# A change to a kernel

A Trainium2 kernel in raw Bass. Each change is traced through the code before it is run; then its result is given, and at the end why.

## The inputs

From the reference program:

~~~python
D_MODEL = 1024
BATCH = 1
SEQ = 512
DEPTH = 2
GRID_W = 64
CTX_LEN = 256
N_MIXERS = 2
N_FNET_LAYERS = (DEPTH + 1) // 2
N_RWKV_LAYERS = DEPTH // 2
N_VRES_LAYERS = N_RWKV_LAYERS - 1
FNET_GROUPS = 4
FNET_GROUP_DIM = D_MODEL // FNET_GROUPS
HEAD_SIZE = 64
N_HEADS = D_MODEL // HEAD_SIZE
D_DECAY_LORA = 64
D_AAA_LORA = 64
D_MV_LORA = 32
D_GATE_LORA = 128
N_DIRS = 2
N_EXPERTS = 16
D_EXPERT = 1024
CAPACITY_FACTOR = 2
NORM_EPS = 1e-6
LNX_EPS = 64e-5
CHUNK = 128
D_MIX = D_MODEL
GMLP_HEADS = 4
GMLP_HEAD_DIM = 64
GMLP_W = GMLP_HEADS * GMLP_HEAD_DIM
SSD_HEADS = 6
SSD_HEAD_DIM = 64
SSD_W = SSD_HEADS * SSD_HEAD_DIM
SSD_GROUPS = 2
SSD_STATE = 64
SSD_CONV = 4
SSD_XBC = SSD_W + 2 * SSD_GROUPS * SSD_STATE
MLA_HEADS = 6
MLA_NOPE = 64
MLA_ROPE = 32
MLA_V = 64
MLA_W = MLA_HEADS * MLA_V
MLA_Q_RANK = 384
MLA_KV_RANK = 256
ROPE_BASE = 10000.0
D_FF = 4 * D_MODEL
EPS = 1e-6
IN_WIDTHS = (2 * GMLP_W, SSD_W, SSD_XBC, SSD_HEADS, MLA_Q_RANK, MLA_KV_RANK, MLA_ROPE)
def setup_inputs(seed=0):
    out = dict(first_inputs(seed))
    for name, value in second_inputs(seed + 1).items():
        if name != "x":
            out[name + "_2"] = value
    return out
def setup_inputs(seed=0):
    import zlib
    import numpy as np
    out = dict(_drawn_inputs(seed))
    spreads = {}
    factors = {'ada_b': 3.055,
     'fnet_bo': 8.0,
     'rw_w1': 3.51,
     'rw_w2': 3.481,
     'rw_lnx_b': 8.0,
     'gmlp_v_norm_g_2': 8.0,
     'gmlp_b_s_2': 8.0,
     'ssd_conv_b_2': 2.832,
     'ssd_norm_g_2': 4.084,
     'mla_q_norm_g_2': 8.0,
     'mla_kv_norm_g_2': 8.0,
     'final_norm_g_2': 2.816}
    for name, (base, spread) in spreads.items():
        noise = np.random.default_rng([zlib.crc32(name.encode()), seed]).standard_normal(out[name].shape)
        drawn = base * np.exp(spread * noise) if base else spread * noise
        out[name] = __import__('jax').numpy.asarray(drawn.astype(out[name].dtype))
    for name, factor in factors.items():
        out[name] = (out[name] * factor).astype(out[name].dtype)
    return out
~~~

## The kernel

This version passes the check below. Parts that the changes do not touch are left out, as marked.

~~~python
import math
from contextlib import ExitStack
import numpy as np
import concourse.bass as bass
from concourse import mybir
F32 = mybir.dt.float32
F32R = mybir.dt.float32r
ALU = mybir.AluOpType
ACT = mybir.ActivationFunctionType
AX = mybir.AxisListType.X
P = 128
D = 1024
KT = D // P
TX, TC = 512, 256
TA = TX + TC
SEGS = ((0, TX), (TX, TC))
XSEG = ((0, TX),)
NE = 16
CAPX, CAPC = 2 * TX // NE, 2 * TC // NE
SLOT = 2048
NSLOT = 8
CH = 64
NCHX, NCHC = TX // CH, TC // CH
NCH = NCHX + NCHC
LEVELS = 6
STREAMS = ("kk", "kka0", "kka1", "kd0", "kd1", "lw0", "lw1", "v", "r", "g")
VEC_PARTS = {}
STOP = None
def vec_layout():
    off, at = 0, {}
# ... lines 31 to 35 left out
        at[name] = off
        off += n
    return at, off
VEC, NVEC = vec_layout()
def weight_plan(a):
    plan = []
    def cols(name, src, width=256):
# ... lines 43 to 103 left out
def build(nc, a, out, table):
    marks = {}
    ctx = ExitStack()
    with ctx:
        def sb(name, shape):
            return ctx.enter_context(nc.sbuf_tensor(name, shape, F32))
        def semaphore(name):
# ... lines 111 to 115 left out
        X, X_r = both("X", [P, KT, TA])
        H, H_r = both("H", [P, KT, TA])
        ring, ring_r = both("ring", [P, NSLOT, SLOT])
        vec = sb("vec", [P, NVEC])
        ident = sb("ident", [P, P])
        ones = sb("ones", [P, P])
        bones = sb("bones", [P, P])
        id64 = sb("id64", [P, 64])
        iota = sb("iota", [P, 64])
# ... lines 125 to 131 left out
        ps = ctx.enter_context(nc.psum_tensor("ps", [P, 8, 512], F32))
        dram = {s: nc.dram_tensor(f"st_{s}", (P, KT, TA), F32).ap() for s in STREAMS}
# ... lines 134 to 144 left out
        sems = {
            "T": semaphore("tensor_done"), "V": semaphore("vector_done"),
            "A": semaphore("scalar_done"), "G": semaphore("pool_done"),
            "const": semaphore("constants_loaded"), "out": semaphore("output_stored"),
        }
        for i in range(NSLOT):
            sems[f"slot{i}"] = semaphore(f"weight_slot_{i}_loaded")
        for i in range(5):
            sems[f"st{i}"] = semaphore(f"stage_tile_{i}_stored_by_pool")
            sems[f"sa{i}"] = semaphore(f"stage_tile_{i}_stored_by_scalar")
        for i in range(2):
            sems[f"ld{i}"] = semaphore(f"chunk_buffer_{i}_loaded")
        sems["aux"] = semaphore("stage_constants_loaded")
        tensor_done, vector_done, scalar_done, pool_done = (sems[e] for e in "TVAG")
        inputs_in, constants_in, output_out = sems["const"], sems["aux"], sems["out"]
        count = dict.fromkeys(sems, 0)
        waited = {}
        def did(e, ins, name=None, by=1):
            count[e] += by
            if name is not None:
                assert name not in marks, name
                marks[name] = (e, count[e])
        def at(step):
            e, v = table.get(step, ("T", 1)) if not table else table[step]
            return sems[e], v
        def later(eng, step):
            e, v = table.get(step, ("T", 1)) if not table else table[step]
            fresh = waited.get((eng.engine, e), 0) < v
            if fresh:
                waited[eng.engine, e] = v
            return fresh
        def own(eng, e):
            waited[eng.engine, e] = count[e]
            return sems[e], count[e]
        def phase(eng, e, name):
            marks[f"ph.{name}.{e}"] = (e, count[e])
            for other in "TVAG":
                if other != e and table and table[f"ph.{name}.{other}"][1] > 0:
                    if later(eng, f"ph.{name}.{other}"):
                        eng.wait_ge(*at(f"ph.{name}.{other}"))
        owner = [None] * 8
        nbank = [0]
        def bank(pe, key):
            b = nbank[0] % 8
            nbank[0] += 1
            if owner[b] is not None:
                if later(pe, "free." + owner[b]):
                    pe.wait_ge(*at("free." + owner[b]))
            owner[b] = key
            marks["bank." + key] = ("bank", b)
            return ps[:, b, :]
        def tile(eng, key):
            if later(eng, key):
                eng.wait_ge(*at(key))
            return ps[:, table["bank." + key][1] if table else 0, :]
        plan = weight_plan(a)
        place = {name: (i % NSLOT, src.shape if src is not None else None) for i, (name, src) in enumerate(plan)}
        def weight(pe, name, of=ring):
            if later(pe, "w." + name):
                pe.wait_ge(*at("w." + name))
            s, (rows, cols) = place[name]
# ... lines 206 to 239 stand in the diff
        NEXT = {"moe0": "n1", "post": "m1", "moe1": "fg", "wout0": "n30", "mlp0": "n21", "wout1": "n31", "mlp1": "end"}
        EARLY = list(NEXT.values()) if STOP is None else list(NEXT.values())[:-1]
        def residual_scalar(act, tag, segs, norm, tiles=range(KT)):
            w = sum(s[1] for s in segs)
            for m in tiles if norm in EARLY else ():
                if later(act, f"{tag}.x{m}"):
                    act.wait_ge(*at(f"{tag}.x{m}"))
                did(A_, act.activation(H[:, m, 0:w], X[:, m, 0:w], ACT.Square).then_inc(scalar_done, 1), f"{norm}.sq{m}")
        def norm_sum(dve, norm, k, w):
# ... lines 249 to 252 left out
            did(V, dve.tensor_tensor(H[:, 0, 0:w], H[:, 0, 0:w], H[:, k, 0:w], ALU.add).then_inc(vector_done, 1))
# ... lines 254 to 256 left out
        def norm_scalar(act, tag, segs, n, shift):
            w = sum(s[1] for s in segs)
            rs = small_rs
            for k in range(KT) if tag not in EARLY else ():
                did(A_, act.activation(H[:, k, 0:w], X[:, k, 0:w], ACT.Square).then_inc(scalar_done, 1), f"{tag}.sq{k}")
# ... lines 262 to 264 left out
            if shift:
                for k in range(KT):
                    if later(act, f"{tag}.g{k}"):
                        act.wait_ge(*at(f"{tag}.g{k}"))
                    for i, (s0, sn) in enumerate(segs):
# ... lines 270 to 272 left out
        def norm_tensor(pe, tag, segs):
            if later(pe, f"{tag}.sum"):
                pe.wait_ge(*at(f"{tag}.sum"))
            for s0, sn in segs:
                b = bank(pe, f"{tag}.ss{s0}")
                did(T_, pe.matmul(b[:, 0:sn], ones[:, :], H[:, 0, s0:s0 + sn], start=True, stop=True).then_inc(tensor_done, 1), f"{tag}.ss{s0}")
        def norm_vector(dve, tag, segs, gain, shift):
# ... lines 280 to 283 left out
            for step in [f"free.{tag}.ss{s0}" for s0, _ in segs]:
                if later(dve, step):
                    dve.wait_ge(*at(step))
# ... lines 287 to 324 left out
        def ada_vector(dve, i):
# ... lines 326 to 335 left out
            for n in range(2):
                sc = ada[:, 24 * n + 8:24 * n + 16, :]
                g = vec[:, VEC["norm_g"] + 16 * i + 8 * n:VEC["norm_g"] + 16 * i + 8 * n + 8]
                did(V, dve.scalar_tensor_tensor(gsc[:, n, :, :], sc, 1.0,
                                                g.unsqueeze(2).to_broadcast([P, KT, 2]), ALU.add, ALU.mult).then_inc(vector_done, 1), f"gsc{i}.{n}")
            dve.wait_ge(*own(dve, V))
        def part(dve, i, n):
            t = tile(dve, f"ada{i}.{n}")
            o = VEC["ada_b"] + 48 * i + 12 * n
            did(V, dve.tensor_tensor(ada[:, 12 * n:12 * n + 12, :], t[:, 0:24].rearrange("p (m c) -> p m c", c=2),
                                     vec[:, o:o + 12].unsqueeze(2).to_broadcast([P, 12, 2]), ALU.add).then_inc(vector_done, 1), f"free.ada{i}.{n}")
# ... lines 347 to 451 left out
        def experts_tensor(pe, i, gather, spread):
# ... lines 453 to 495 left out
            for e in range(NE):
                xs = XS((e // 4) % 2)
                def first(nm):
# ... lines 499 to 824 left out
        def rw_vector(dve):
# ... lines 826 to 872 left out
            for m in range(KT):
# ... lines 874 to 883 left out
                else:
                    if later(dve, "s.lw1.4"):
                        dve.wait_ge(*at("s.lw1.4"))
                    if later(dve, "s.lw1.5"):
                        dve.wait_ge(*at("s.lw1.5"))
                    if later(dve, "s.lw1.6"):
                        dve.wait_ge(*at("s.lw1.6"))
                    if later(dve, "s.lw1.7"):
                        dve.wait_ge(*at("s.lw1.7"))
# ... lines 893 to 901 left out
                did(V, dve.scalar_tensor_tensor(ST[0], KS[m % 2], col("kk", m), RN, ALU.mult, ALU.mult).then_inc(vector_done, 1))
# ... lines 903 to 910 left out
        def rw_scalar(act):
            def store_decay(n):
# ... lines 913 to 915 left out
                did(f"sa{n % 4}", act.dma_start(*stored(f"lw{d}", m, n % 4, TA)).then_inc(sems[f"sa{n % 4}"], 16), f"s.lw{d}.{m}", by=16)
            def store_keys(m):
                if later(act, f"kout.{m}"):
                    act.wait_ge(*at(f"kout.{m}"))
                for s, stream in enumerate(("kk", "kka0", "kka1", "kd0", "kd1")):
                    did(f"sa{s}", act.dma_start(*stored(stream, m, s, TA)).then_inc(sems[f"sa{s}"], 16), f"s.{stream}.{m}", by=16)
# ... lines 922 to 940 left out
            for m in range(KT):
# ... lines 942 to 944 left out
                for s0, sn in SEGS:
                    t = tile(act, f"k.{m}.{s0}")
                    did(A_, act.activation(KS[m % 2][:, s0:s0 + sn], t[:, 0:sn], ACT.Copy).then_inc(scalar_done, 1), f"free.k.{m}.{s0}")
                marks[f"ks.{m}"] = (A_, count[A_])
                act.wait_ge(*own(act, A_))
                if m:
                    for step in [f"kn.{m - 1}.{s0}" for s0, _ in SEGS]:
                        if later(act, step):
                            act.wait_ge(*at(step))
                did(A_, act.activation(SQ, KS[m % 2], ACT.Square, scale=col("kk", m)).then_inc(scalar_done, 1), f"ksq.{m}")
# ... lines 955 to 966 left out
            if later(act, f"s.kd1.{KT - 1}"):
                act.wait_ge(*at(f"s.kd1.{KT - 1}"))
            if later(act, f"s.kd0.{KT - 1}"):
                act.wait_ge(*at(f"s.kd0.{KT - 1}"))
            if later(act, f"s.kka1.{KT - 1}"):
                act.wait_ge(*at(f"s.kka1.{KT - 1}"))
            if later(act, f"s.kka0.{KT - 1}"):
                act.wait_ge(*at(f"s.kka0.{KT - 1}"))
            if later(act, f"s.kk.{KT - 1}"):
                act.wait_ge(*at(f"s.kk.{KT - 1}"))
            n = 0
            for tag in ("v", "r", "g"):
                if tag == "g":
                    lora("lg", 0, ACT.Sigmoid, XSEG)
                for m in range(KT):
# ... lines 982 to 985 left out
                    for s0, sn in SEGS if tag == "v" else XSEG:
                        t = tile(act, f"{tag}.{m}.{s0}")
                        did(A_, act.activation(ST[s][:, s0:s0 + sn], t[:, 0:sn], ACT.Copy).then_inc(scalar_done, 1), f"free.{tag}.{m}.{s0}")
                    marks[f"{tag}o.{m}"] = (A_, count[A_])
                    n += 1
        def rw_pool(pool):
            def store(stream, m, s, w, after):
                if later(pool, after):
                    pool.wait_ge(*at(after))
                did(f"st{s}", pool.dma_start(*stored(stream, m, s, w)).then_inc(sems[f"st{s}"], 16), f"s.{stream}.{m}", by=16)
# ... lines 996 to 1003 left out
            for s in range(4):
                pool.wait_ge(sems[f"st{s}"], count[f"st{s}"])
            for step in [f"s.{x}.{KT - 1}" for x in ("kk", "kka0", "kka1", "kd0", "kd1")]:
                if later(pool, step):
                    pool.wait_ge(*at(step))
        LD = H[:, :, :].rearrange("p k t -> p (k t)").rearrange("p (b s n) -> p b s n", b=2, s=6)
# ... lines 1010 to 1017 left out
        BK = [take_scr(KT, 2, CH) for _ in range(2)]
        AR = [[take_scr(KT, 2, CH) for _ in range(2)],
# ... lines 1020 to 1023 left out
        SC = [take_scr(NE, 128), held(0, 0, NE, 128)]
        NM4 = [take_scr(LEVELS * 8, CH), None]
        NM = [[NM4[0][:, 8 * l:8 * l + 8, :] for l in range(LEVELS)],
              [held(1 + l // 4, (l % 4) * 512, 8, CH) for l in range(LEVELS)]]
        XI, XT, GT, QB = ([take_scr(8, CH), held(3, 512 * n, 8, CH)] for n in range(4))
        BKT = [take_scr(NE, CH), held(2, 1024, NE, CH)]
        SV = [take_scr(NE, CH), held(4, 0, NE, CH)]
        ZS = [take_scr(8, CH) for _ in range(2)]
        MD = take_scr(2, 128)
        LM = take_scr(2, LEVELS * CH)
        RST = take_scr(512)
        PT = take_scr(4, 8)
        def units():
            for step in range(NCH):
                pair = []
                for d in range(2):
                    s = step - NCHC
                    if s < 0:
                        c = NCHX + (step if d == 0 else NCHC - 1 - step)
                    else:
                        c = s if d == 0 else NCHX - 1 - s
                    pair.append((2 * step + d, d, c, s >= 0, s < NCHX // 2))
                yield pair
        def rows(q):
            return slice(64 * q, 64 * q + 64)
        def odd(t, q):
            return t.rearrange("p (j q) c -> p j q c", q=2)[:, :, q, :]
        def pairs(t):
            return t[:, 0:256].rearrange("p (j c) -> p j c", c=CH)
        def chunk_streams(d, img):
# ... lines 1054 to 1084 stand in the diff
                    if later(act, f"til{u - 1}"):
                        act.wait_ge(*at(f"til{u - 1}"))
                if later(act, f"cs{u}"):
                    act.wait_ge(*at(f"cs{u}"))
                did(A_, act.activation(EM, EM, ACT.Exp).then_inc(scalar_done, 1))
                did(A_, act.activation(EN, CS, ACT.Exp, scale=-1.0).then_inc(scalar_done, 1))
                did(A_, act.activation(EP, CS, ACT.Exp).then_inc(scalar_done, 1), f"exps{u}")
            steps = list(units())
            did("sa0", act.dma_start(RST, a["rst"]).then_inc(sems["sa0"], 16), by=16)
            did("sa0", act.dma_start(MD[:, :, :], a["md"].rearrange("p (d c) -> p d c", d=2)).then_inc(sems["sa0"], 16), by=16)
            did("sa0", act.dma_start(LM[:, :, :], a["lm"].rearrange("p (d c) -> p d c", d=2)).then_inc(sems["sa0"], 16), "wkvc", by=16)
            for u, d, c, img, first in steps[0]:
                for n, s in chunk_streams(d, False):
                    did(f"sa{1 + d}", act.dma_start(LD[:, d, n, :].rearrange("p (k t) -> p k t", t=CH),
                                                dram[s][:, :, c * CH:c * CH + CH]).then_inc(sems[f"sa{1 + d}"], 16), by=16)
                marks[f"ld{u}"] = (f"sa{1 + d}", count[f"sa{1 + d}"])
            exps(*steps[0][0])
# ... lines 1102 to 1110 stand in the diff
                            t = tile(act, f"G{u}.{l}.{g}")
                            did(A_, act.activation(GT[d][:, 4 * g:4 * g + 4, :], pairs(t), ACT.Copy).then_inc(scalar_done, 1), f"free.G{u}.{l}.{g}")
                    if n + 1 < len(steps) and l >= 4:
                        exps(*steps[n + 1][l - 4])
                for u, d, c, img, first in pair:
                    for g in range(2):
                        t = tile(act, f"Q{u}.{g}")
                        did(A_, act.activation(QB[d][:, 4 * g:4 * g + 4, :], pairs(t), ACT.Copy).then_inc(scalar_done, 1), f"free.Q{u}.{g}")
                for u, d, c, img, first in pair:
                    for g in range(2):
                        t = pairs(tile(act, f"S{u}.{g}"))
                        for q in range(2):
                            did(A_, act.activation(odd(SV[d][rows(1 - q), 8 * g:8 * g + 8, :], q), t[rows(1 - q)], ACT.Copy).then_inc(scalar_done, 1))
                        marks[f"free.S{u}.{g}"] = (A_, count[A_])
        def wkv_vector(dve):
            did(V, dve.memset(ZS[0][:, :, :], 0.0).then_inc(vector_done, 1))
            did(V, dve.memset(ZS[1][:, :, :], 0.0).then_inc(vector_done, 1), "z0")
# ... lines 1128 to 1130 left out
            def v3(t):
                return t.rearrange("p (j t) -> p j t", t=CH)
            def flat(t):
                return t.rearrange("p j t -> p (j t)")
            def scan(u, d, c, img, first):
                if later(dve, f"ld{u}"):
                    dve.wait_ge(*at(f"ld{u}"))
                ld = LD[:, d]
                cs, lw = (CS, ld[:, 4, :]) if d == 0 else (CS[:, ::-1], ld[:, 4, ::-1])
                did(V, dve.tensor_tensor_scan(cs, RST, lw, 0.0, ALU.mult, ALU.add).then_inc(vector_done, 1))
                dve.wait_ge(*own(dve, V))
                did(V, dve.tensor_tensor(EM, CS, ld[:, 4, :], ALU.subtract).then_inc(vector_done, 1), f"cs{u}")
            def tildes(u, d, c, img, first):
                ld = LD[:, d]
# ... lines 1145 to 1150 left out
                did(V, dve.scalar_tensor_tensor(r[:, :, 0, :], v3(ld[:, 2, :]), -1.0, v3(EM), ALU.mult, ALU.mult).then_inc(vector_done, 1))
                if img:
                    did(V, dve.tensor_tensor(r[:, :, 1, :], v3(ld[:, 5, :]), v3(EP), ALU.mult).then_inc(vector_done, 1))
                for q in range(2):
                    did(V, dve.tensor_tensor(b[rows(q), :, 1 - q, :], v3(ld[rows(q), 3, :]), v3(EN[rows(q)]), ALU.mult).then_inc(vector_done, 1))
                    did(V, dve.tensor_tensor(b[rows(q), :, q, :], v3(ld[rows(q), 0, :]), v3(EN[rows(q)]), ALU.mult).then_inc(vector_done, 1))
                e = CH - 1 if d == 0 else 0
                did(V, dve.tensor_copy(PT[:, u % 4, :], v3(EP)[:, :, e]).then_inc(vector_done, 1), f"til{u}")
            steps = list(units())
            for un in steps[0]:
                scan(*un)
                tildes(*un)
            idb = id64[:, :].unsqueeze(1).to_broadcast([P, 8, CH])
            for n, pair in enumerate(steps):
# ... lines 1165 to 1175 stand in the diff
                    did(V, dve.tensor_tensor(XI[d][:, :, :], NM[d][0], idb, ALU.add).then_inc(vector_done, 1), f"xi{u}.0.0")
                    marks[f"xi{u}.0.1"] = marks[f"xi{u}.0.0"]
# ... lines 1178 to 1189 stand in the diff
                            t = pairs(tile(dve, f"P{u}.{l}.{g}"))
                            x = XI[d][:, 4 * g:4 * g + 4, :]
                            did(V, dve.tensor_tensor(x, t, x, ALU.add).then_inc(vector_done, 1), f"xi{u}.{l}.{g}")
                            marks[f"free.P{u}.{l}.{g}"] = (V, count[V])
                        if l < LEVELS - 1:
                            dve.wait_ge(*own(dve, V))
                            for g in range(2):
                                did(V, dve.transpose(flat(XT[d][:, 4 * g:4 * g + 4, :]),
                                                     flat(XI[d][:, 4 * g:4 * g + 4, :])).then_inc(vector_done, 1), f"xt{u}.{l}.{g}")
                    if n + 1 < len(steps):
                        if l >= 4:
                            tildes(*steps[n + 1][l - 4])
                        if l in (3, 4):
                            scan(*steps[n + 1][l - 3])
                if img:
                    for u, d, c, img, first in pair:
                        for g in range(2):
                            t = pairs(tile(dve, f"Y{u}.{g}"))
                            y = YA[:, 4 * g:4 * g + 4, c * CH:c * CH + CH]
                            ins = dve.tensor_copy(y, t) if first else dve.tensor_tensor(y, t, y, ALU.add)
                            did(V, ins.then_inc(vector_done, 1), f"free.Y{u}.{g}")
                for u, d, c, img, first in pair:
                    for g in range(2):
                        t = pairs(tile(dve, f"Z{u}.{g}"))
                        z = ZS[d][:, 4 * g:4 * g + 4, :]
                        did(V, dve.tensor_tensor(z, t, z, ALU.add).then_inc(vector_done, 1), f"free.Z{u}.{g}")
                dve.wait_ge(*own(dve, V))
                for u, d, c, img, first in pair:
                    z = ZS[d][:, :, :]
                    did(V, dve.tensor_tensor(z, z, PT[:, u % 4, :].unsqueeze(2).to_broadcast([P, 8, CH]), ALU.mult).then_inc(vector_done, 1), f"zn{u}")
        def wkv_tensor(pe):
            def each(g):
                return [(j, q, slice((j % 4) * CH, (j % 4) * CH + CH)) for j in range(4 * g, 4 * g + 4) for q in range(2)]
            for pair in units():
                for u, d, c, img, first in pair:
                    bk, ar = BK[d], AR[(u // 2) % 2][d]
                    if later(pe, f"til{u}"):
                        pe.wait_ge(*at(f"til{u}"))
# ... lines 1228 to 1230 left out
                    for g in range(2):
                        for q in range(2):
# ... lines 1233 to 1236 left out
                            did(T_, ins.then_inc(tensor_done, 1), f"A{u}.{2 * g + q}")
# ... lines 1238 to 1250 left out
                for l in range(1, LEVELS):
                    for u, d, c, img, first in pair:
                        if later(pe, f"nm{u}.{l}"):
                            pe.wait_ge(*at(f"nm{u}.{l}"))
                        for g in range(2):
# ... lines 1256 to 1258 left out
                            for j, q, o in each(g):
                                ins = pe.matmul(b[rows(q), o], NM[d][l][rows(q), j, :], XT[d][rows(q), j, :],
                                                start=True, stop=True)
                            did(T_, ins.then_inc(tensor_done, 1), f"G{u}.{l}.{g}")
                    for u, d, c, img, first in pair:
                        for g in range(2):
# ... lines 1265 to 1267 left out
                            if later(pe, f"xi{u}.{l - 1}.{g}"):
                                pe.wait_ge(*at(f"xi{u}.{l - 1}.{g}"))
                            for j, q, o in each(g):
                                ins = pe.matmul(b[rows(q), o], GT[d][rows(q), j, :], XI[d][rows(q), j, :],
                                                start=True, stop=True)
                            did(T_, ins.then_inc(tensor_done, 1), f"P{u}.{l}.{g}")
                for u, d, c, img, first in pair:
                    ar = AR[(u // 2) % 2][d]
                    if later(pe, f"free.V{u}.0"):
                        pe.wait_ge(*at(f"free.V{u}.0"))
                    if later(pe, f"free.V{u}.1"):
                        pe.wait_ge(*at(f"free.V{u}.1"))
                    for step in [f"zn{u - 2}"] if u >= 2 else []:
                        if later(pe, step):
                            pe.wait_ge(*at(step))
                    for g in range(2):
# ... lines 1284 to 1290 stand in the diff
                    for g in range(2):
                        b = bank(pe, f"S{u}.{g}")
                        if later(pe, f"free.Q{u}.{g}"):
                            pe.wait_ge(*at(f"free.Q{u}.{g}"))
                        if later(pe, f"xi{u}.{LEVELS - 1}.{g}"):
                            pe.wait_ge(*at(f"xi{u}.{LEVELS - 1}.{g}"))
                        for j, q, o in each(g):
                            ins = pe.matmul(b[rows(q), o], XI[d][rows(q), j, :], QB[d][rows(q), j, :], start=True, stop=True)
                        did(T_, ins.then_inc(tensor_done, 1), f"S{u}.{g}")
                if img:
                    for u, d, c, img, first in pair:
                        ar = AR[(u // 2) % 2][d]
                        for g in range(2):
                            b = bank(pe, f"Y{u}.{g}")
# ... lines 1305 to 1313 stand in the diff
                        b = bank(pe, f"Z{u}.{g}")
                        if later(pe, f"free.S{u}.{g}"):
                            pe.wait_ge(*at(f"free.S{u}.{g}"))
                        if later(pe, f"free.T{u}.1"):
                            pe.wait_ge(*at(f"free.T{u}.1"))
                        for j, q, o in each(g):
                            ins = pe.matmul(b[rows(q), o], BKT[d][:, 2 * j + q, :], SV[d][:, 2 * j + q, :],
                                            start=True, stop=True)
                        did(T_, ins.then_inc(tensor_done, 1), f"Z{u}.{g}")
            for n in range(5):
                marks[f"wf.hold.{n}"] = (T_, count[T_])
        PL = [S(4096 + 2560 * b, 5, 512) for b in range(4)]
        PW = [[S(14336 + 2560 * b + 512 * n, 512) for n in range(5)] for b in range(2)]
        def post_pool(pool):
            for m in range(KT):
# ... lines 1329 to 1335 left out
                did(G_, pool.tensor_tensor(YC, YC, BV, ALU.add).then_inc(pool_done, 1))
                pool.wait_ge(*own(pool, G_))
                did(G_, pool.tensor_tensor(YA[:, m, :], YC, PL[m % 4][:, 4, :], ALU.mult).then_inc(pool_done, 1), f"yo.{m}")
# ... lines 1339 to 1374 left out
        def post_scalar(act):
            def loads(m):
                for n, s in enumerate(("r", "kd0", "kd1", "v", "g")):
                    did(f"sa{m % 4}", act.dma_start(PL[m % 4][:, n, :], dram[s][:, m, 0:TX]).then_inc(sems[f"sa{m % 4}"], 16), by=16)
                marks[f"pl.{m}"] = (f"sa{m % 4}", count[f"sa{m % 4}"])
# ... lines 1380 to 1410 left out
        def post_tensor(pe):
            def one(key, src, after=None):
# ... lines 1413 to 1416 left out
                did(T_, pe.matmul(b, bones[:, :], src, start=True, stop=True).then_inc(tensor_done, 1), key)
# ... lines 1418 to 1424 left out
            linear_tensor(pe, "wo", "wo", lambda k, s0, sn: YA[:, k, s0:s0 + sn], XSEG, lambda k: f"yo.{k}")
# ... lines 1426 to 1442 left out
        def mla_pool(pool, l):
            did("aux", pool.dma_start(TR[HR, :, :], a["rope"].rearrange("p (s t) -> p s t", s=2)).then_inc(constants_in, 16), by=16)
            did("aux", pool.dma_start(NEG, a["neg"]).then_inc(constants_in, 16), f"mlac{l}", by=16)
# ... lines 1446 to 1887 left out
        def ssd_vector(dve, l):
# ... lines 1889 to 1960 left out
            for c in range(4):
# ... lines 1962 to 1965 left out
                for g in range(2):
                    dd = DEC[rows(g), 1, 6 * c + 3 * g:6 * c + 3 * g + 3].unsqueeze(2).to_broadcast([64, 3, 64])
                    did(V, dve.tensor_tensor(STT_[rows(g), :].rearrange("p (h c) -> p h c", c=64),
                                             HS[rows(g), c, :].rearrange("p (h c) -> p h c", c=64), dd, ALU.mult).then_inc(vector_done, 1))
# ... lines 1970 to 1973 left out
            for m in range(3):
# ... lines 1975 to 1977 left out
                for q in range(2):
                    if later(dve, f"{t0}ea{2 * m + q}"):
                        dve.wait_ge(*at(f"{t0}ea{2 * m + q}"))
                    did(V, dve.tensor_tensor(MIX[rows(q), 2 + m, :], to[rows(q), :], ABS[rows(q), 2 * m + q, :], ALU.mult).then_inc(vector_done, 1))
# ... lines 1982 to 2062 left out
        def mlp_scalar(act, l):
            t0 = f"i{l}."
            slots = mlp_slots(l)
            def high_weights(j):
# ... lines 2067 to 2069 left out
                if j >= 2:
                    if later(act, "wf." + slots[j - 2][4]):
                        act.wait_ge(*at("wf." + slots[j - 2][4]))
                did(A_, act.activation(WHI[j % 2], ring[:, place[name][0], :], ACT.Copy).then_inc(scalar_done, 1), f"wh.{name}")
            high_weights(0)
            for k in range(KT):
                did(A_, act.activation(HHI[:, k, :], H[:, k, 0:TX], ACT.Copy).then_inc(scalar_done, 1), f"{t0}hh{k}")
            high_weights(1)
            for j, (half, kind, i, n, name) in enumerate(slots):
                if kind == 1:
# ... lines 2080 to 2085 left out
                    for f in (16 * half + 2 * i, 16 * half + 2 * i + 1):
                        if later(act, f"{t0}rl{f}"):
                            act.wait_ge(*at(f"{t0}rl{f}"))
                        if half and f == 16:
                            if later(act, f"wf.{slots[15][4]}"):
                                act.wait_ge(*at(f"wf.{slots[15][4]}"))
                        did(A_, act.activation(HBH[:, f % 16, :], RL[:, f % 2, :], ACT.Copy).then_inc(scalar_done, 1), f"{t0}hbh{f}")
# ... lines 2093 to 2096 left out
        def mlp_vector(dve, l):
            t0 = f"i{l}."
            slots = mlp_slots(l)
            def low_weights(j):
# ... lines 2101 to 2104 left out
                did(V, dve.tensor_tensor(ring_r[:, at_slot, :], ring[:, at_slot, :], WHI[j % 2].bitcast(F32), ALU.subtract).then_inc(vector_done, 1), f"ws.{name}")
            low_weights(0)
            for k in range(KT):
                if later(dve, f"{t0}hh{k}"):
                    dve.wait_ge(*at(f"{t0}hh{k}"))
                did(V, dve.tensor_tensor(H_r[:, k, 0:TX], H[:, k, 0:TX], HHI[:, k, :].bitcast(F32), ALU.subtract).then_inc(vector_done, 1), f"{t0}hl{k}")
            low_weights(1)
            for j, (half, kind, i, n, name) in enumerate(slots):
# ... lines 2113 to 2127 left out
        def stages():
            names = ["ada0", "n0", "fnet", "m0", "moe0", "ada1", "n1", "rw", "wkv", "post", "m1", "moe1", "fg"]
            for l in range(2):
                names += [f"n2{l}", f"mla{l}", f"gmlp{l}", f"ssd{l}", f"wout{l}", f"n3{l}", f"mlp{l}"]
            names = names[:names.index(STOP) + 1] if STOP else names
            return names + ["end"]
        def vgain(name, i):
# ... lines 2135 to 2140 stand in the diff
                pe.wait_ge(*at("const"))
            for st in stages():
                if st in ("ada0", "ada1"):
                    ada_tensor(pe, int(st[3]))
                elif st in ("n0", "m0", "n1"):
                    norm_tensor(pe, st, SEGS)
                elif st == "m1" or st == "fg" or st[:2] in ("n2", "n3") or st == "end":
                    norm_tensor(pe, st, XSEG)
                elif st == "fnet":
                    fnet_tensor(pe)
                elif st[:3] == "moe":
                    moe_tensor(pe, int(st[3]))
                elif st == "rw":
                    rw_tensor(pe)
                elif st == "wkv":
                    wkv_tensor(pe)
                elif st == "post":
                    post_tensor(pe)
                elif st[:3] == "mla":
                    mla_tensor(pe, int(st[3]))
                elif st[:4] == "gmlp":
                    gmlp_tensor(pe, int(st[4]))
                elif st[:3] == "ssd":
                    ssd_tensor(pe, int(st[3]))
                elif st[:4] == "wout":
                    l = int(st[4])
                    linear_tensor(pe, f"wo{l}", f"i{l}.wout", lambda k, s0, sn: MIX[:, k, s0:s0 + sn], XSEG,
                                  lambda k: f"i{l}.mix")
                elif st[:3] == "mlp":
                    mlp_tensor(pe, int(st[3]))
                if st not in ("ada0", "ada1", "end"):
                    phase(pe, T_, st)
        @block.vector
        def _(dve):
# ... lines 2175 to 2179 left out
            if later(dve, "const"):
                dve.wait_ge(*at("const"))
            did(V, dve.tensor_scalar(small[:, 32:40], vec[:, VEC["ka"]:VEC["ka"] + 8], -1.0, 1.0, ALU.mult, ALU.add).then_inc(vector_done, 1))
            for st in stages():
# ... lines 2184 to 2189 left out
                elif st == "fg":
                    norm_vector(dve, st, XSEG, vgain("final_g", 0), False)
                    dve.wait_ge(*own(dve, V))
                    for k in range(KT):
                        did(V, dve.tensor_copy(X[:, k, 0:TX], H[:, k, 0:TX]).then_inc(vector_done, 1))
# ... lines 2195 to 2198 left out
                elif st == "end":
                    if STOP is None:
                        norm_vector(dve, st, XSEG, vgain("fin2", 0), False)
                    else:
# ... lines 2203 to 2207 left out
                        did(V, dve.tensor_copy(H[:, :, 0:TX], X[:, :, 0:TX]).then_inc(vector_done, 1))
# ... lines 2209 to 2233 left out
        def _(act):
            if later(act, "const"):
                act.wait_ge(*at("const"))
            if later(act, "eps"):
                act.wait_ge(*at("eps"))
            did(A_, act.activation(csil[:, :, 0:2], vec[:, VEC["c"]:VEC["c"] + 16].rearrange("p (k c) -> p k c", c=2),
                                   ACT.Silu).then_inc(scalar_done, 1), "csil")
            for st in stages():
                if st in ("n0", "m0", "n1"):
                    norm_scalar(act, st, SEGS, KT, (0,) if st[0] == "n" else (24,))
                elif st == "m1":
                    norm_scalar(act, st, XSEG, KT, (24,))
                elif st == "fg" or st[:2] in ("n2", "n3") or st == "end":
                    norm_scalar(act, st, XSEG, KT, None)
                elif st == "fnet":
                    fnet_scalar(act)
                elif st[:3] == "moe":
                    moe_scalar(act, int(st[3]))
                elif st == "rw":
                    rw_scalar(act)
                elif st == "wkv":
                    wkv_scalar(act)
                elif st == "post":
                    post_scalar(act)
                elif st[:3] == "mla":
                    mla_scalar(act, int(st[3]))
                elif st[:4] == "gmlp":
                    gmlp_scalar(act, int(st[4]))
                elif st[:3] == "ssd":
                    ssd_scalar(act, int(st[3]))
                elif st[:4] == "wout":
                    residual_scalar(act, f"wo{st[4]}", XSEG, NEXT[st])
                elif st[:3] == "mlp":
                    mlp_scalar(act, int(st[3]))
                if st not in ("ada0", "ada1", "end"):
                    phase(act, A_, st)
                    act.wait_ge(*own(act, A_))
        @block.gpsimd
        def _(pool):
            for st in stages():
                if st[:3] == "moe":
                    moe_pool(pool, int(st[3]))
                elif st == "rw":
                    rw_pool(pool)
                elif st == "wkv":
                    wkv_pool(pool)
                elif st == "post":
                    post_pool(pool)
                elif st[:3] == "mla":
                    mla_pool(pool, int(st[3]))
                elif st[:4] == "gmlp":
                    gmlp_pool(pool, int(st[4]))
                elif st[:3] == "ssd":
                    ssd_pool(pool, int(st[3]))
                if st not in ("ada0", "ada1", "end"):
                    phase(pool, G_, st)
                    if count[G_]:
                        pool.wait_ge(*own(pool, G_))
# ... lines 2292 to 2296 left out
def constants():
# ... lines 2298 to 2311 left out
    c["iota"] = np.tile(np.arange(64), (P, 1))
    e = np.arange(NE)[:, None, None]
    pair = 2 * np.arange(8)[None, :, None] + (i // 64)[None, None]
# ... lines 2315 to 2339 left out
def layout(x):
# ... lines 2341 to 2354 left out
    vecs = np.zeros((P, NVEC), np.float32)
# ... lines 2356 to 2375 left out
def kernel(**inputs):
# ... lines 2377 to 2379 left out
    table = {}
    for _ in range(2):
        nc = bacc.Bacc("TRN2", target_bir_lowering=False, num_devices=1)
        aps = {k: nc.dram_tensor(f"in_{k}", v.shape, mybir.dt.from_np(v.dtype), kind="ExternalInput").ap()
               for k, v in arrays.items()}
        out = nc.dram_tensor("outT", (D, TX), F32, kind="ExternalOutput").ap()
        table = build(nc, aps, out, table)
    r = run_bass_kernel_spmd(nc, [{f"in_{k}": v for k, v in arrays.items()}], core_ids=[0])
    return np.ascontiguousarray(r.results[0]["outT"].T)[None]
~~~

## The check

Each version is built for the chip and then run in the instruction-level simulator with its race detector on. The run must end, and the outputs must be finite and agree with the reference within bounds. A version can fail by a data race, a semaphore race, a deadlock, NaN or inf, wrong values, a read of memory that it has not written, or a refusal by the build. The simulator fills memory that was never written with NaN and refuses most reads of bytes that still belong to an earlier tile. The race detector takes semaphore waits and drains, with what follows from them, as order. Queue order serves between TensorE's matmuls and transposes, except in the row-tile case below; on another engine it does not order a compute instruction's write after an earlier compute instruction's read, whatever the distance. It also counts as data races, when nothing orders them, two engines on one PSUM bank and 32-partition quadrant, reads included; two matmuls from different row tiles of one tiling mode into one bank and quadrant; and two Pool instructions in which different Q7 cores both read or both write the same 16 partitions, the cores being counted from each operand's start partition. A wait on an engine's compute instruction covers its earlier compute instructions. Most reads of SBUF or PSUM bytes last written under another tensor's name are refused, padding included.

## Change 1, to the kernel above

~~~diff
--- before.py
+++ after.py
@@ -206,34 +206,24 @@
             n = max(1, rows // P)
             return of[0:min(P, rows), s, 0:n * cols].rearrange("p (k c) -> p k c", c=cols)
         block = ctx.enter_context(nc.Block())
-        @block.sync
-        def _(sp):
-            def load(dst, src, name):
-                did("const", sp.dma_start(dst, src).then_inc(inputs_in, 16), by=16)
-            load(vec[:, :], a["vecs"], "c")
-            load(ident[:, :], a["ident"], "c")
-            load(bones[:, :], a["bones"], "c")
-            load(id64[:, :], a["id64"], "c")
-            load(iota[:, :], a["iota"], "c")
-            load(X[:, :, 0:TX], a["xT"].rearrange("(k p) t -> p k t", p=P), "c")
-            load(X[:, :, TX:TA], a["ctxT"].rearrange("(k p) t -> p k t", p=P), "c")
-            marks["const"] = ("const", count["const"])
-            for i, (name, src) in enumerate(plan):
-                if STOP is not None and not table.get("wf." + name) and table:
-                    break
-                if src is None:
-                    continue
-                if i >= NSLOT:
-                    if later(sp, "wf." + plan[i - NSLOT][0]):
-                        sp.wait_ge(*at("wf." + plan[i - NSLOT][0]))
-                rows, cols = src.shape
-                n = max(1, rows // P)
-                dst = ring[0:min(P, rows), i % NSLOT, 0:n * cols].rearrange("p (k c) -> p k c", c=cols)
-                did(f"slot{i % NSLOT}", sp.dma_start(dst, src.rearrange("(k p) c -> p k c", p=min(P, rows))).then_inc(sems[f"slot{i % NSLOT}"], 16), "w." + name, by=16)
-            if later(sp, "final"):
-                sp.wait_ge(*at("final"))
-            did("out", sp.dma_start(out.rearrange("(k p) t -> p k t", p=P), H[:, :, 0:TX]).then_inc(output_out, 16), by=16)
-            sp.wait_ge(sems["out"], 16)
+        def wkv_loads(sp):
+            for step in [f"s.{x}.{KT - 1}" for x in ("kk", "kka0", "kka1", "kd0", "kd1")]:
+                if later(sp, step):
+                    sp.wait_ge(*at(step))
+            for m in range(4, KT):
+                for step in (f"s.lw1.{m}", f"s.v.{m}", f"s.r.{m}", f"s.g.{m}"):
+                    if later(sp, step):
+                        sp.wait_ge(*at(step))
+            for pair in list(units())[1:]:
+                for u, d, c, img, first in pair:
+                    if later(sp, f"til{u - 2}"):
+                        sp.wait_ge(*at(f"til{u - 2}"))
+                    if later(sp, f"V{u - 2}.1"):
+                        sp.wait_ge(*at(f"V{u - 2}.1"))
+                    for n, s in chunk_streams(d, img):
+                        did(f"ld{d}", sp.dma_start(LD[:, d, n, :].rearrange("p (k t) -> p k t", t=CH),
+                                                   dram[s][:, :, c * CH:c * CH + CH]).then_inc(sems[f"ld{d}"], 16), by=16)
+                    marks[f"ld{u}"] = (f"ld{d}", count[f"ld{d}"])
         V, A_, T_, G_ = "V", "A", "T", "G"
         def col(name, i):
             return vec[:, VEC[name] + i:VEC[name] + i + 1]
@@ -1054,31 +1044,21 @@
             names = [f"kd{d}", "v", "kk", f"kka{d}", f"lw{d}"] + (["r"] if img else [])
             return sorted(enumerate(names), key=lambda x: x[0] != 4)
         def wkv_pool(pool):
-            def loads(u, d, c, img, first):
-                if u >= 2:
-                    if later(pool, f"til{u - 2}"):
-                        pool.wait_ge(*at(f"til{u - 2}"))
-                    if later(pool, f"V{u - 2}.1"):
-                        pool.wait_ge(*at(f"V{u - 2}.1"))
-                for n, s in chunk_streams(d, img):
-                    did(f"ld{d}", pool.dma_start(LD[:, d, n, :].rearrange("p (k t) -> p k t", t=CH),
-                                                          dram[s][:, :, c * CH:c * CH + CH]).then_inc(sems[f"ld{d}"], 16), by=16)
-                marks[f"ld{u}"] = (f"ld{d}", count[f"ld{d}"])
             steps = list(units())
             if later(pool, "wkvc"):
                 pool.wait_ge(*at("wkvc"))
             for n, pair in enumerate(steps):
                 for l in range(LEVELS):
                     for u, d, c, img, first in pair:
-                        if later(pool, f"sc{u}.3"):
-                            pool.wait_ge(*at(f"sc{u}.3"))
-                        for q in range(2):
-                            did(G_, pool.tensor_tensor(
-                                NM[d][l][rows(1 - q)], odd(SC[d][rows(1 - q)], q)[:, :, 0:CH],
-                                LM[rows(1 - q), d, l * CH:l * CH + CH].unsqueeze(1).to_broadcast([64, 8, CH]), ALU.mult).then_inc(pool_done, 1))
-                        marks[f"nm{u}.{l}"] = (G_, count[G_])
-                    if n + 1 < len(steps) and l in (2, 3):
-                        loads(*steps[n + 1][l - 2])
+                        if later(pool, f"nb{u}.3"):
+                            pool.wait_ge(*at(f"nb{u}.3"))
+                        if n and later(pool, f"P{u - 2}.{LEVELS - 1}.1"):
+                            pool.wait_ge(*at(f"P{u - 2}.{LEVELS - 1}.1"))
+                        if l == 0 and n and later(pool, f"xi{u - 2}.0.0"):
+                            pool.wait_ge(*at(f"xi{u - 2}.0.0"))
+                        did(G_, pool.tensor_tensor(
+                            NM[d][l], odd(SC[d], 1)[:, :, 0:CH],
+                            LM[:, d, l * CH:l * CH + CH].unsqueeze(1).to_broadcast([P, 8, CH]), ALU.mult).then_inc(pool_done, 1), f"nm{u}.{l}")
         def wkv_scalar(act):
             def exps(u, d, c, img, first):
                 if u:
@@ -1102,9 +1082,23 @@
             exps(*steps[0][1])
             for n, pair in enumerate(steps):
                 for u, d, c, img, first in pair:
+                    for b4 in range(4):
+                        t = tile(act, f"A{u}.{b4}").rearrange("p (h c) -> p h c", c=128)
+                        g, q = divmod(b4, 2)
+                        if n and later(act, f"nm{u - 2}.{LEVELS - 1}"):
+                            act.wait_ge(*at(f"nm{u - 2}.{LEVELS - 1}"))
+                        did(A_, act.activation(odd(SC[d][rows(1 - q), 8 * g:8 * g + 8, :], 1)[:, :, 0:CH],
+                                               t[rows(1 - q), :, 0:CH], ACT.Copy).then_inc(scalar_done, 1), f"nb{u}.{b4}")
+                for u, d, c, img, first in pair:
                     for q in range(2):
                         t = tile(act, f"T{u}.{q}")
                         did(A_, act.activation(odd(BKT[d], q), t.rearrange("p (h c) -> p h c", c=CH), ACT.Copy).then_inc(scalar_done, 1), f"free.T{u}.{q}")
+                for u, d, c, img, first in pair:
+                    for g in range(2):
+                        t = tile(act, f"V{u}.{g}")[0:64, :].rearrange("p (j q c) -> p j q c", q=2, c=CH)
+                        for q in range(2):
+                            did(A_, act.activation(odd(SV[d][rows(q), 8 * g:8 * g + 8, :], q), t[:, :, q, :], ACT.Copy).then_inc(scalar_done, 1))
+                        marks[f"free.V{u}.{g}"] = (A_, count[A_])
                 for l in range(1, LEVELS):
                     for u, d, c, img, first in pair:
                         for g in range(2):
@@ -1165,11 +1159,15 @@
                 for u, d, c, img, first in pair:
                     for b4 in range(4):
                         t = tile(dve, f"A{u}.{b4}").rearrange("p (h c) -> p h c", c=128)
-                        w = 128 if img else CH
                         g, q = divmod(b4, 2)
-                        did(V, dve.tensor_tensor(odd(SC[d][:, 8 * g:8 * g + 8, :], q)[:, :, 0:w], t[:, :, 0:w],
-                                                 MD[:, d, 0:w].unsqueeze(1).to_broadcast([P, 4, w]), ALU.mult).then_inc(vector_done, 1), f"sc{u}.{b4}")
-                        marks[f"free.A{u}.{b4}"] = (V, count[V])
+                        if later(dve, f"nb{u}.{b4}"):
+                            dve.wait_ge(*at(f"nb{u}.{b4}"))
+                        did(V, dve.tensor_tensor(odd(SC[d][rows(q), 8 * g:8 * g + 8, :], 0)[:, :, 0:CH], t[rows(q), :, 0:CH],
+                                                 MD[rows(q), d, 0:CH].unsqueeze(1).to_broadcast([64, 4, CH]), ALU.mult).then_inc(vector_done, 1))
+                        if img:
+                            did(V, dve.tensor_tensor(odd(SC[d][:, 8 * g:8 * g + 8, :], q)[:, :, CH:2 * CH], t[:, :, CH:2 * CH],
+                                                     MD[:, d, CH:2 * CH].unsqueeze(1).to_broadcast([P, 4, CH]), ALU.mult).then_inc(vector_done, 1))
+                        marks[f"free.A{u}.{b4}"] = marks[f"sc{u}.{b4}"] = (V, count[V])
                 for u, d, c, img, first in pair:
                     if later(dve, f"nm{u}.0"):
                         dve.wait_ge(*at(f"nm{u}.0"))
@@ -1178,12 +1176,6 @@
                     dve.wait_ge(*own(dve, V))
                     did(V, dve.transpose(flat(XT[d][:, :, :]), flat(XI[d][:, :, :])).then_inc(vector_done, 1), f"xt{u}.0.0")
                     marks[f"xt{u}.0.1"] = marks[f"xt{u}.0.0"]
-                for u, d, c, img, first in pair:
-                    for g in range(2):
-                        t = tile(dve, f"V{u}.{g}")[0:64, :].rearrange("p (j q c) -> p j q c", q=2, c=CH)
-                        for q in range(2):
-                            did(V, dve.tensor_copy(odd(SV[d][rows(q), 8 * g:8 * g + 8, :], q), t[:, :, q, :]).then_inc(vector_done, 1))
-                        marks[f"free.V{u}.{g}"] = (V, count[V])
                 for l in range(1, LEVELS):
                     for u, d, c, img, first in pair:
                         for g in range(2):
@@ -1284,7 +1276,7 @@
                         b = bank(pe, f"Q{u}.{g}")
                         for j, q, o in each(g):
                             pe.matmul(b[rows(1 - q), o], ar[rows(q), j, 0, :], ZS[d][rows(q), j, :], start=True, stop=False)
-                            ins = pe.matmul(b[rows(1 - q), o], SC[d][rows(q), 2 * j + q, 0:CH],
+                            ins = pe.matmul(b[rows(1 - q), o], SC[d][rows(q), 2 * j, 0:CH],
                                             SV[d][rows(q), 2 * j + q, :], start=False, stop=True)
                         did(T_, ins.then_inc(tensor_done, 1), f"Q{u}.{g}")
                 for u, d, c, img, first in pair:
@@ -1305,9 +1297,10 @@
                             if later(pe, f"free.S{u}.{g}"):
                                 pe.wait_ge(*at(f"free.S{u}.{g}"))
                             for j, q, o in each(g):
-                                pe.matmul(b[rows(q), o], ZS[d][rows(q), j, :], ar[rows(q), j, 1, :], start=True, stop=False)
+                                pe.matmul(b[rows(q), o], ZS[d][rows(q), j, :], ar[rows(q), j, 1, :], start=j == 4 * g, stop=False)
+                            for j, q, o in each(g):
                                 ins = pe.matmul(b[rows(q), o], SV[d][:, 2 * j + q, :], SC[d][:, 2 * j + q, CH:2 * CH],
-                                                start=False, stop=True)
+                                                start=False, stop=j == 4 * g + 3)
                             did(T_, ins.then_inc(tensor_done, 1), f"Y{u}.{g}")
                 for u, d, c, img, first in pair:
                     for g in range(2):
@@ -2135,6 +2128,36 @@
             return lambda s, k: col(name, 8 * i + k)
         def again(n):
             return lambda s, k: gsc[:, n, k, s:s + 1]
+        @block.sync
+        def _(sp):
+            def load(dst, src, name):
+                did("const", sp.dma_start(dst, src).then_inc(inputs_in, 16), by=16)
+            load(vec[:, :], a["vecs"], "c")
+            load(ident[:, :], a["ident"], "c")
+            load(bones[:, :], a["bones"], "c")
+            load(id64[:, :], a["id64"], "c")
+            load(iota[:, :], a["iota"], "c")
+            load(X[:, :, 0:TX], a["xT"].rearrange("(k p) t -> p k t", p=P), "c")
+            load(X[:, :, TX:TA], a["ctxT"].rearrange("(k p) t -> p k t", p=P), "c")
+            marks["const"] = ("const", count["const"])
+            for i, (name, src) in enumerate(plan):
+                if STOP is not None and not table.get("wf." + name) and table:
+                    break
+                if src is None:
+                    continue
+                if name == "wo.0":
+                    wkv_loads(sp)
+                if i >= NSLOT:
+                    if later(sp, "wf." + plan[i - NSLOT][0]):
+                        sp.wait_ge(*at("wf." + plan[i - NSLOT][0]))
+                rows, cols = src.shape
+                n = max(1, rows // P)
+                dst = ring[0:min(P, rows), i % NSLOT, 0:n * cols].rearrange("p (k c) -> p k c", c=cols)
+                did(f"slot{i % NSLOT}", sp.dma_start(dst, src.rearrange("(k p) c -> p k c", p=min(P, rows))).then_inc(sems[f"slot{i % NSLOT}"], 16), "w." + name, by=16)
+            if later(sp, "final"):
+                sp.wait_ge(*at("final"))
+            did("out", sp.dma_start(out.rearrange("(k p) t -> p k t", p=P), H[:, :, 0:TX]).then_inc(output_out, 16), by=16)
+            sp.wait_ge(sems["out"], 16)
         @block.tensor
         def _(pe):
             if later(pe, "const"):
~~~

### Trace

1. The hunks, in order.
- Hunk 1: the sync block leaves its early place. `wkv_loads(sp)` is defined: waits on `s.*` stores, `til{u-2}`, `V{u-2}.1`, then DMAs into `LD[:, d]` on `ld{d}`.
- Hunk 2: Pool loses `loads`. `NM[d][l]` becomes one 128-partition op reading `odd(SC[d], 1)[:, :, 0:CH]`, with waits on `nb{u}.3`, `P{u-2}.5.1`, `xi{u-2}.0.0`.
- Hunk 3: ScalarE copies `t[rows(1-q), :, 0:CH]` of bank `A{u}.{b4}` into odd slots of SC (`nb`), and takes over the `V` bank evacuation into SV.
- Hunk 4: VectorE waits on `nb`, writes `rows(q)` masked into even slots, and columns CH:2CH only if `img`.
- Hunk 5: VectorE's `V` evacuation is removed.
- Hunk 6: the Q matmul reads slot `2 * j`.
- Hunk 7: Y matmuls split into two loops with `start=j == 4 * g`.
- Hunk 8: the sync block returns later, calling `wkv_loads` at `wo.0`.

2. SC layout. For b4 = 2g+q the old code wrote slot 8g+2h+q, all 128 rows, times MD. Q read rows(q) of slot 2j+q, Pool read rows(1-q) of it. Now rows(q) go to slot 2j and rows(1-q) to slot 2j+1. With q=0 and q=1, both slot sets get all 128 rows in columns 0:64. Q's `SC[d][rows(q), 2 * j, 0:CH]` matches. Pool's full read of odd slots gives rows(1-q) the data of bank q, as before. Shapes [64,4,64] and [128,8,64] agree. Every byte read is written under SC first.

3. The MD factor is gone from the NM path: NM = raw A × LM instead of raw × MD × LM. Is it the same? Only if MD is 1 wherever LM is nonzero. The lines building `md` and `lm` are left out, so this stays open as a possible wrong value.

4. Bank A with two readers. VectorE waits `nb{u}.{b4}` before its reads, so ScalarE's read is finished. `free.A` is marked on VectorE after that wait, so TensorE's reuse covers both. ScalarE may read PSUM and write SBUF from the same start partition. Closed by `dve.wait_ge(*at(f"nb{u}.{b4}"))`.

5. SC write-after-read. ScalarE's writes at trip n wait `nm{u-2}.5`, Pool's last read. VectorE's writes to even slots and CH:2CH follow `tile(dve, A{u})`, and A{u} follows Q{u-2} and Y{u-2} on TensorE. Pool reads columns 0:64 of odd slots while VectorE writes columns 64:128 of them: disjoint bytes. NM rewrite: `P{u-2}.5.1` covers every G{u-2} read, and `xi{u-2}.0.0` covers VectorE's read of `NM[d][0]`.

6. Pool neighbours. The old ops started at partitions 64 and 0. The new ones all start at 0, so each core touches the same 16 partitions in every operand, and consecutive ops cannot cross cores.

7. SV on ScalarE. The copy has the same operands as the old VectorE copy. Writes of `rows(q)` follow `tile(act, V{u}.g)`, which follows Q{u-2}, Z{u-2} and Y{u-2} on TensorE, the earlier readers. Q waits `free.V{u}.0` and `.1`. ScalarE's own S copy writes rows(1-q), disjoint. ScalarE order is nb, T, V, G; TensorE produces A, then the left-out part 1238-1250 (T, V), then G. Eight A banks fill all eight banks; the ninth request waits `free.A{u}.0`, which needs only `nb{u}.0`, which needs A and `nm{u-2}.5`. Pool's `nm{u-2}.5` needs only trip n-1 and earlier marks. No cycle appears.

8. SP loads against the weight ring. SP stops issuing weights at `wo.0` until the last load, u=23, which waits `til21` and `V21.1`. wkv_tensor as printed calls no `weight`, and `wf.hold.{n}` is marked at its end. The wait on `wf.` for `wo.0` comes after `wkv_loads`. Plan lines are left out; entries before `wo.0` wait only on slots eight back. No cycle is shown.

9. Removed waits. Pool had waited at the end of rw for all `st0..3` and the five key stores, and passed `phase(pool, rw)` and `wkvc`. SP now waits the `.7` key stores, whose semaphores sa0..sa4 also carried `lw` stores, and m=4..7 of lw1, v, r, g, which span the four rotating semaphores. Slot rotation (982-985) is left out. For H overwrite: `til0` follows VectorE's phase rw waits on TensorE, ScalarE and its own count, so rw reads of H are covered.

10. LD overwrite and `ld` counts. For u=2: waits `til0` (VectorE, covers scan 0 and tildes 0) and `V0.1` (TensorE read of LD). Five DMAs bring ld0 to 80; scan(2) waits 80. u=4 waits `til2`, after that wait, so increments never overlap. From step 4, six DMAs add 96 each. Last u=23 waits `til21`. Same waits as Pool had, and no counter can be met by mixed groups.

11. Y flags. g=0: first loop j=0 q=0 start, j=0 q=1 start, j=1..3 without. The Trainium skill, PSUM — Partial Sum Buffer, states that `first_mm` clears bits for the whole bank on the quadrants written, and that a later matmul overwrites where the bit is clear. q=0 clears quadrants 0-1, q=1 clears 2-3. j=1..3 write columns 64:256 with clear bits and overwrite. The second loop accumulates on set bits. g=1 starts at j=4 alike. The values are right under written-bit tracking.

12. Row tiles in Y. ZS matmuls use K=64 from partition 64q and write rows(q): different row tiles land in different quadrants. The second loop uses K=128, output rows(q), one row tile. A K=64 matmul at row 64 (j=3, q=1, quadrants 2-3) precedes K=128 matmuls into the same bank; these are different tiling modes, and the counted race is across row tiles of one mode, so queue order serves. Q keeps both matmuls at row tile q into rows(1-q). A check on interleaved start and stop groups in one bank is possible: q=1 starts while q=0 is open, but on other quadrants, which the same page calls independent.

13. Build order. The sync body is now defined after `units`, `LD` and `chunk_streams`, so the names exist. `marks["ld{u}"]` for u≥2 is set once by SP, for u<2 by ScalarE. In the first pass an empty table yields ("T",1); the second pass has all marks, including `nb`, `xi{u-2}.0.0` and `P{u-2}.5.1`. Plain fp32 copies are legal on the SP queue.

14. Weighing. No certain fault was found. Possible ones: a refusal of the interleaved Y groups, a missed store before SP's loads on unseen rotation lines, and wrong values if LM is not inside MD. The riskiest new access is ScalarE and VectorE on bank A, closed by the `nb{u}.{b4}` wait, and next the SC overwrite, closed by the `nm{u-2}.5` wait. The version is expected to pass.

Verdict before the run: it passes the check (chance of passing: 70 in 100).

### Result

The version passed the check. It also gave the right result on a Trainium2 chip.

## Why change 1 passed

A near version failed with a data race:

~~~text
PsumBankConflict: PSUM bank conflict (core 0): Activation READ(ps) and the earlier DVE READ(ps) both use PSUM bank 3, partitions 64-95, and nothing orders them: the earlier instruction is DVE instruction #846 and engine Activation is only synchronized with DVE instructions through #831.
Prior Instruction I-21538 : DVE TensorTensor out=[dt.float32@scr_set+10304:[[22900, 128], [256, 4], [1, 64]]] in=[dt.float32@ps_set+1600:[[4096, 128], [128, 4], [1, 64]], dt.float32@scr_set+20544:[[22900, 128], [0, 4], [1, 64]]] op=AluOpType.mult  update:S[vector_done]++1
[cut]
~~~

From that version to this one (the hunks that bear on the fault; 3 others are left out):

~~~diff
--- before.py
+++ after.py
@@ -1091,5 +1089,5 @@
                             act.wait_ge(*at(f"nm{u - 2}.{LEVELS - 1}"))
                         did(A_, act.activation(odd(SC[d][rows(1 - q), 8 * g:8 * g + 8, :], 1)[:, :, 0:CH],
-                                               t[rows(1 - q), :, 0:CH], ACT.Copy).then_inc(scalar_done, 1), f"also.A{u}.{b4}")
+                                               t[rows(1 - q), :, 0:CH], ACT.Copy).then_inc(scalar_done, 1), f"nb{u}.{b4}")
                 for u, d, c, img, first in pair:
                     for q in range(2):
@@ -1163,4 +1161,6 @@
                         t = tile(dve, f"A{u}.{b4}").rearrange("p (h c) -> p h c", c=128)
                         g, q = divmod(b4, 2)
+                        if later(dve, f"nb{u}.{b4}"):
+                            dve.wait_ge(*at(f"nb{u}.{b4}"))
                         did(V, dve.tensor_tensor(odd(SC[d][rows(q), 8 * g:8 * g + 8, :], 0)[:, :, 0:CH], t[rows(q), :, 0:CH],
                                                  MD[rows(q), d, 0:CH].unsqueeze(1).to_broadcast([64, 4, CH]), ALU.mult).then_inc(vector_done, 1))
~~~

The change gives each `A{u}.{b4}` bank two readers, ScalarE and VectorE. The Trainium skill, PSUM — Partial Sum Buffer, states that two engines on one bank and 32-partition quadrant at the same time collide, reads included, and the check counts this as a race when nothing orders them. ScalarE reads `t[rows(1 - q), :, 0:CH]`. VectorE's first multiply reads `rows(q)`, other quadrants, but the `if img:` multiply reads `t[:, :, CH:2 * CH]` on all 128 partitions, so it shares ScalarE's quadrants; different columns give no protection. `dve.wait_ge(*at(f"nb{u}.{b4}"))` puts both VectorE reads after ScalarE's copy. `free.A` is marked after that wait, so bank reuse follows both readers.

The near version lacks that wait. Its message names an Activation READ and a DVE READ of bank 3, partitions 64-95, unordered. The prior instruction I-21538 is a DVE multiply over 128 partitions, `[[4096, 128], [128, 4], [1, 64]]` at `ps_set+1600`, which is 3·512+64: columns 64:128 of each 128-column group of bank 3, the `img` multiply. The Activation instruction is cut from the message; it is likely the SC copy with q = 0, rows 64-127. Message and skill page agree. In the old kernel VectorE alone read these banks. The chip run also gave the right result; no chip run of the near version is shown.

The trace in hindsight. Step 4 decided it: it named the two readers of bank A and closed them with the `nb{u}.{b4}` wait, though it did not single out the `img` multiply as the read sharing quadrants. One detail of step 9 is false: `store_decay` counts its `lw` stores on `sa{n % 4}` and stores only the even n, so they went to sa0 and sa2, and sa1, sa3 and sa4 carried none; the verdict does not rest on it. Steps 3, 7, 8 and 9 rested on left-out lines (`md` and `lm`, the T and V matmuls, the plan, the store rotation). The run settles their doubts: values agree without the MD factor on the NM path, nothing deadlocks, the detector reports no unordered store before SP's loads, and the interleaved Y groups of step 12 are accepted.

To carry over. When a second engine is added as a reader of a PSUM bank, list the partition quadrants of every read by both engines, conditional ones such as `if img:` included. Any shared quadrant needs a semaphore wait between the two readers, even at disjoint columns.
